# A change to a kernel

A Trainium2 kernel in Tile. Each change is traced through the code before it is run; then its result is given, and at the end why.

## The inputs

From the reference program:

~~~python
D_MODEL = 1024
BATCH = 1
SEQ = 512
DEPTH = 1
N_META = 16
BLOCK_Q = 128
DIFF_HEADS = 8
DIFF_HEAD_DIM = 64
DIFF_V_DIM = 2 * DIFF_HEAD_DIM
DIFF_QK = DIFF_HEADS * 2 * DIFF_HEAD_DIM
DIFF_WIDTH = DIFF_HEADS * DIFF_V_DIM
SB_HEADS = 16
SB_HEAD_DIM = 64
SB_WIDTH = SB_HEADS * SB_HEAD_DIM
IN_SIZES = [DIFF_QK, DIFF_QK, DIFF_WIDTH, DIFF_WIDTH,
            SB_WIDTH, SB_WIDTH, SB_WIDTH, SB_WIDTH,
            D_MODEL, D_MODEL]
IN_OFFSETS = [int(v) for v in np.cumsum(IN_SIZES)[:-1]]
N_IN = int(sum(IN_SIZES))
DN_ALPHA = (2.0 * DEPTH) ** 0.25
DN_BETA = (8.0 * DEPTH) ** -0.25
LN_EPS = 1e-5
RMS_EPS = 1e-5
kernel_name = 'hybrid_diffattn_stickbreaking_gated_merge'
_drawn_inputs = setup_inputs
def setup_inputs(seed: int = 0) -> dict:
    key = jax.random.key(seed)
    ks = jax.random.split(key, 14)
    f32 = jnp.float32
    x = jax.random.normal(ks[0], (BATCH, SEQ, D_MODEL), f32)
    meta_tokens = jax.random.normal(ks[1], (N_META, D_MODEL), f32)
    emb_ln_g = 1.0 + 0.02 * jax.random.normal(ks[2], (D_MODEL,), f32)
    emb_ln_b = 0.02 * jax.random.normal(ks[3], (D_MODEL,), f32)
    col_scale = np.concatenate([np.full((n,), DN_BETA if i in (2, 6) else 1.0, np.float32)
                                for i, n in enumerate(IN_SIZES)])
    w_in = jax.random.normal(ks[4], (DEPTH, D_MODEL, N_IN), f32) * (D_MODEL ** -0.5) * jnp.asarray(col_scale)
    b_gate = 0.01 * jax.random.normal(ks[5], (DEPTH, 2, D_MODEL), f32)
    diff_lambda = 0.1 * jax.random.normal(ks[6], (DEPTH, 4, DIFF_HEAD_DIM), f32)
    diff_subln_g = 1.0 + 0.02 * jax.random.normal(ks[7], (DEPTH, DIFF_V_DIM), f32)
    w_br_diff = jax.random.normal(ks[8], (DEPTH, DIFF_WIDTH, D_MODEL), f32) * (DIFF_WIDTH ** -0.5) * DN_BETA
    w_br_sb = jax.random.normal(ks[9], (DEPTH, SB_WIDTH, D_MODEL), f32) * (SB_WIDTH ** -0.5) * DN_BETA
    w_out = jax.random.normal(ks[10], (DEPTH, D_MODEL, D_MODEL), f32) * (D_MODEL ** -0.5) * DN_BETA
    ln_g = 1.0 + 0.02 * jax.random.normal(ks[11], (DEPTH, D_MODEL), f32)
    ln_b = 0.02 * jax.random.normal(ks[12], (DEPTH, D_MODEL), f32)
    return {'x': x, 'meta_tokens': meta_tokens, 'emb_ln_g': emb_ln_g, 'emb_ln_b': emb_ln_b,
            'w_in': w_in, 'b_gate': b_gate, 'diff_lambda': diff_lambda, 'diff_subln_g': diff_subln_g,
            'w_br_diff': w_br_diff, 'w_br_sb': w_br_sb, 'w_out': w_out, 'ln_g': ln_g, 'ln_b': ln_b}
def setup_inputs(seed=0):
    import zlib
    import numpy as np
    out = dict(_drawn_inputs(seed))
    spreads = {}
    factors = {'meta_tokens': 4.293,
     'emb_ln_g': 2.765,
     'emb_ln_b': 2.734,
     'b_gate': 34.679,
     'diff_lambda': 5.519,
     'diff_subln_g': 34.807,
     'ln_g': 7.984,
     'ln_b': 8.168}
    for name, (base, spread) in spreads.items():
        noise = np.random.default_rng([zlib.crc32(name.encode()), seed]).standard_normal(out[name].shape)
        drawn = base * np.exp(spread * noise) if base else spread * noise
        out[name] = __import__('jax').numpy.asarray(drawn.astype(out[name].dtype))
    for name, factor in factors.items():
        out[name] = (out[name] * factor).astype(out[name].dtype)
    return out
~~~

## The kernel

This version passes the check below. Parts that the changes do not touch are left out, as marked.

~~~python
from contextlib import ExitStack
import concourse.bass as bass
import concourse.tile as tile
from concourse import mybir
from concourse.bass import ds, ts
from concourse.masks import make_identity
from concourse._compat import with_exitstack
F32 = mybir.dt.float32
F32R = mybir.dt.float32r
BF16 = mybir.dt.bfloat16
AF = mybir.ActivationFunctionType
ALU = mybir.AluOpType
PSUM = bass.MemoryType.PSUM
P = 128
D = 1024
KT = D // P
S = 512
M = 16
L = M + S
NB = S // P
H2 = L // 2
EPS = 1e-5
LAM_INIT = 0.8 - 0.6
DN_ALPHA = 2.0 ** 0.25
NKEY = [M + P * (i + 1) for i in range(NB)]
AOFF = [0, 256, 640, 1152]
AW = 1792
ZOFF = [0, 144, 416, 816]
ZW = 1344
# ... lines 30 to 37 stand in the diff
def hybrid_block_kernel(ctx: ExitStack, tc: tile.TileContext, x, meta, emb_g, emb_b, w_in, b_gate,
                        diff_lambda, subln_g, w_br_d, w_br_s, w_out, ln_g, ln_b, out):
    nc = tc.nc
    v, s, g, pe = nc.vector, nc.scalar, nc.gpsimd, nc.tensor
    w_in = w_in[0].rearrange("(k p) n -> p k n", p=P)
    w_br_d = w_br_d[0].rearrange("(k p) n -> p k n", p=P)
    w_br_s = w_br_s[0].rearrange("(k p) n -> p k n", p=P)
    w_out = w_out[0].rearrange("(k p) n -> p k n", p=P)
    const = ctx.enter_context(tc.tile_pool(name="const", bufs=1))
    hpool = ctx.enter_context(tc.tile_pool(name="hT", bufs=1))
    wpool = ctx.enter_context(tc.tile_pool(name="w", bufs=3))
    ypool = ctx.enter_context(tc.tile_pool(name="y", bufs=1))
    gpool = ctx.enter_context(tc.tile_pool(name="g", bufs=6))
    dram = ctx.enter_context(tc.tile_pool(name="dram", bufs=1, space=bass.MemoryType.DRAM))
    early = ExitStack()
    apool = early.enter_context(tc.tile_pool(name="a", bufs=3))
    pj = ctx.enter_context(tc.tile_pool(name="pj", bufs=3, space=PSUM))
    psc = ctx.enter_context(tc.tile_pool(name="psc", bufs=2, space=PSUM))
    ptp = ctx.enter_context(tc.tile_pool(name="ptp", bufs=2, space=PSUM))
    pav = ctx.enter_context(tc.tile_pool(name="pav", bufs=1, space=PSUM))
    UNITS = [("d", h) for h in range(8)] + [("s", p) for p in range(8)]
    seq = [("qd", 0), ("qd", 1), ("kd", 0), ("vd", 0)]
    for u, (kind, n) in enumerate(UNITS):
        if u + 1 < len(UNITS):
            other, i = UNITS[u + 1]
# ... lines 63 to 70 stand in the diff
    items, names, loads = [], [], []
    for n, (kind, i) in enumerate(seq):
        if kind in ("BD", "BS", "wd", "ws"):
            if kind[0] == "B":
                tiles = [(w_br_d if kind == "BD" else w_br_s)[:, :, ts(2 * i + m, P)] for m in range(2)]
            else:
                tiles = [w_in[:, :, ds(COL[x + kind[1]] + i * P, P)] for x in "kv"]
            (a11, a12), (a21, a22) = [[w[:, ts(k, 4)] for k in range(2)] for w in tiles]
            ring = "rawa" if kind[0] == "B" else "rawk"
            o = len(loads)
            if ring == "rawa":
                loads += [(a11, None, "raw"), (a21, (a11,), ring), (a21, (a22,), ring), (a12, None, "raw"), (a22, None, "raw")]
                items += [o, o + 1, (o + 2, o), o + 3, o + 2, o + 4, (None, o + 3)]
            else:
                loads += [(a11, None, "raw"), (a21, (a11,), ring), (a21, (a22, a11), ring), (a12, None, "raw"),
                          (a21, (a22,), ring), (a22, None, "raw")]
                items += [o, o + 1, o + 2, o + 3, o + 4, o + 5, (o + 2, o + 3)]
        elif n < 4:
            items += [None, None]
        else:
            c = COL[kind] + i * P
            items += [len(loads), len(loads) + 1]
            loads += [(w_in[:, ts(k, 4), c:c + P], None, "raw") for k in range(2)]
        names += [(kind, i)] * (len(items) - len(names))
    for c in range(2):
        loads += [(w_out[:, k, ts(c, 512)], None, "raw") for k in range(KT)]
    WOUT = len(loads) - 2 * KT
    left = [0] * len(loads)
    for item in items:
        for l in item if isinstance(item, tuple) else [item]:
# ... lines 101 to 104 left out
    raw0 = ypool.tile([P, 4, KT, P], F32, tag="ys", name="raw0")
    raws, second, split, sums, later = {}, {}, [], {}, []
    rings = {"raw": (6, []), "rawk": (5, []), "rawa": (4, [])}
    sum_loads, other_loads = [[l for l, x in enumerate(loads) if (x[2] == "rawk") == y] for y in (True, False)]
    state = {"h": 0, "n": 0, "ahead": 4}
    pools = {"raw": wpool}
    def first_load(n):
        kind, i = seq[n]
        nc.sync.dma_start(raw0[:, n], w_in[:, :, ds(COL[kind] + i * P, P)])
    def fetch(most=99):
        for order in (sum_loads, other_loads):
            while order and most:
# ... lines 117 to 123 left out
                if more is not None:
# ... lines 125 to 127 left out
                    else:
                        for n in range(len(more)):
                            later.append((state["n"] + 3 + 3 * n, lambda l=l: added(l)))
                        later.sort(key=lambda x: x[0])
                raws[l] = raw
                log.append(order.pop(0))
                most -= 1
    def added(l):
        if second.get(l):
            placed(second[l].pop(0), ORDERED[3:])
# ... lines 138 to 148 left out
    def hi(h):
        assert len(split) == h
        item = items[h]
        assert not second.get(item)
        raw = raw0[:, h // 2, ts(h % 2, 4)] if item is None else sums.pop(h) if isinstance(item, tuple) else raws[item]
        wh, wl = [wpool.tile([P, 4, P], F32R, tag=w, name=w, bufs=6) for w in ("wh", "wl")]
        split.append((raw, wh, wl))
        s.copy(wh, raw)
# ... lines 157 to 171 left out
    def take(kind, i, count=2):
        h = state["h"]
        assert names[h:h + count] == [(kind, i)] * count, (names[h:h + count], kind, i)
# ... lines 175 to 185 left out
    def placed(work, engines=ORDERED):
        ins = nc.cur_bb.bb.instructions
        n = len(ins)
        work()
        for e in engines:
            new = next((i for i in ins[n:] if i.engine == e), None)
            old = next((ins[m] for m in range(n - 1, max(n - 400, 0), -1) if ins[m].engine == e), None)
            if new is not None and old is not None:
                follow(new, old)
    def keep_order(first, engines=ORDERED):
        before = {}
# ... lines 197 to 246 left out
    hTh = hpool.tile([P, KT, 48 + L], F32R, tag="hTh", name="hTh")[:, :, 48:]
    hTl = hpool.tile([P, KT, 48 + L], F32R, tag="hTl", name="hTl")[:, :, 48:]
# ... lines 249 to 269 left out
    def rstd(i, shift=False):
# ... lines 271 to 273 left out
        if shift:
            nmr[i] = rp.tile([P, 1], F32, tag="nmr", name="nmr")
            g.tensor_tensor(nmr[i], mv[:, 0:1], negone, op=ALU.mult)
            g.tensor_tensor(nmr[i], nmr[i], rs, op=ALU.mult)
    def norm_s(i, o):
        s.activation(xns[i][:, o], xts[i][:, o], AF.Identity, scale=xrs[:, i:i + 1], bias=nmr[i])
    def norm_v(i, o):
        v.tensor_scalar(xns[i][:, o], xts[i][:, o], xmv[:, i, 0:1], xrs[:, i:i + 1], op0=ALU.subtract, op1=ALU.mult)
# ... lines 282 to 284 left out
    A0 = [[apool.tile([P, S], F32R, tag=f"A{c}", name=f"A{c}") for c in range(2)] for n in range(2)]
# ... lines 286 to 289 left out
    def q_lo(n):
        for c, own, _ in reversed(HEADS):
            v.scalar_tensor_tensor(A0[n][c][HI], pss[n][own], 0.125, A0[n][0][own].bitcast(F32), op0=ALU.mult,
# ... lines 293 to 299 left out
    def pair_of(name, dtype=F32, n=L):
# ... lines 301 to 307 left out
    def scaled(b, k, eng=s):
# ... lines 309 to 311 left out
        else:
            v.tensor_scalar(o, i, cols[:, k:k + 1], cols[:, 8 + k:9 + k], op0=ALU.mult, op1=ALU.add)
    def query(n, o, w, k):
        pe.matmul(pss[n][:, ds(o, w)], raw0[:, n, k, :], hF[k][:, ds(M + o, w)], start=(k == 0), stop=(k == KT - 1))
    HALF = slice(M, M + 256), slice(M + 256, L)
    def high(half, k, copy):
        copy(hTh[:, k, HALF[half]], hF[k][:, HALF[half]])
# ... lines 319 to 328 left out
    def norm0():
        norm_v(0, X0)
        norm_s(0, X1)
        s.copy(cols[:, :16], av0[:, :16])
    def mnorm():
        v.tensor_scalar(mn, mt, mmv[:, 0:1], mrs, op0=ALU.subtract, op1=ALU.mult)
# ... lines 335 to 340 left out
    def meta():
        o = hM
        tmv = tm[:, :KT * M].rearrange("p (k m) -> p k m", k=KT)
        v.tensor_tensor(o, tmv, cols[:, 0:8].unsqueeze(2).to_broadcast([P, KT, M]), op=ALU.mult)
# ... lines 345 to 352 left out
    def lam0():
        for c in range(2):
            v.tensor_tensor_reduce(lscr, lamb[:, 2 * c, :], lamb[:, 2 * c + 1, :], 1.0, 0.0, ALU.mult, ALU.add,
# ... lines 356 to 360 left out
    steps = dict(a=scaled, d=lambda b, k: scaled(b, k, v), x=lambda b, k: query(0, P * b, P, k),
                 y=lambda h, k: query(1, 256 * h, 256, k), s=lambda h, k: high(h, k, s.copy),
                 h=lambda h, k: high(h, k, v.tensor_copy), l=low, N=norms, S=stat)
    steps["t"] = lambda i, j: turn(i, tps[i // 2], range(2 * j, 2 * j + 2))
    steps["F"] = fill
    steps["H"], steps["L"] = lambda n, c: hi(2 * n + c), lambda n, c: lo(2 * n + c)
    words = dict(lam0=lam0, lam1=lam1, lam2=lam2, hm=lambda: s.copy(hTh[:, :, :M], hM), lm=low_meta, norm0=norm0, mnorm=mnorm, mturn=mturn, meta=meta, more=more_banks,
                 m0=lambda: stats(4, 0), m1=lambda: stats(4, 1), mr=lambda: rstd(4))
    def order(text):
        for step in text.split():
            if step in words:
                words[step]()
            else:
                steps[step[0]](*map(int, step[1:]))
# ... lines 375 to 387 left out
    s.copy(cols[:, 16:33], tm[:, 128:145])
    s.mul(g08, cols[:, 32:33], 1.0 - LAM_INIT)
    start.close()
    def proj_tok(res, kind, i):
        n = take(kind, i)
        ps = pj.tile([P, 512], F32, tag="pj", name="ps")
        for k in range(KT):
            if k % 4 == 0:
                prep(n + k // 4 + state["ahead"])
            _, wh, wl = split[n + k // 4]
            pe.matmul(ps, wh[:, k % 4, :], hTh[:, k, M:], start=(k == 0), stop=False)
            pe.matmul(ps, wh[:, k % 4, :], hTl[:, k, M:], start=False, stop=False)
            pe.matmul(ps, wl[:, k % 4, :], hTh[:, k, M:], start=False, stop=(k == KT - 1))
            if k < KT - 1:
                yield 0.64
        res.append(ps)
    def proj_pos(res, kind, i):
        n = take(kind, i)
        for c in range(2):
            ps = pj.tile([P, 512], F32, tag="pj", name="ps")
            if n > 4:
                prep(n + c + state["ahead"])
            for k in range(KT):
                _, wh, wl = split[n + k // 4]
                for m, (a, b) in enumerate(((wh, hTh), (wh, hTl), (wl, hTh))):
                    pe.matmul(ps[:, :H2], a[:, k % 4, :], b[:, k, ts(c, H2)], start=(k == 0 and m == 0),
                              stop=(k == KT - 1 and m == 2))
                if k < KT - 1:
                    yield 0.33
            res.append(ps)
            if c == 0:
                yield 0.33
    def gate(n, j, y, store=None):
        res = []
        yield from proj_tok(res, "g" + n, j)
        sg = gpool.tile([P, S], F32, tag="sg", name="sg")
        s.activation(sg, res[0], AF.Sigmoid)
        v.tensor_tensor(sg, res[0], sg, op=ALU.mult)
        y = y()
        g.tensor_tensor(y, sg, y, op=ALU.mult)
# ... lines 428 to 433 stand in the diff
        yield from proj_tok(res, "m" + "ds"[c], j)
        if t is None:
            t = gpool.tile([P, S], F32, tag="sg", name=f"sm{c}")
        s.activation(t, res[0], AF.Sigmoid, bias=cols[:, 16 + 8 * c + j:17 + 8 * c + j])
        sm[c, j] = t
        yield 0.64
    def run(proj, steps=()):
        steps, now = sorted(steps, key=lambda x: x[0]), 0.0
        for part in proj:
            for dt in part:
                now += dt
                while steps and steps[0][0] <= now:
                    steps.pop(0)[1]()
        for _, step in steps:
            step()
    with tc.tile_pool(name="att", bufs=1) as ap:
        apads = []
        for n in range(2):
            a = ap.tile([P, AW], F32, name=f"apad{n}")
            for i in range(NB):
                g.memset(a[:, AOFF[i] + NKEY[i]:(AOFF + [AW])[i + 1]], 0.0)
            apads.append(a)
        tails = {}
        v4d = ap.tile([P, P], F32R, name="v4d")
        v4s = ap.tile([P, 4, 64], F32R, name="v4s")
        for n in ("d", 0, 1):
            tails[n] = (v4d if n == "d" else v4s[:, 2 * n:2 * n + 2].rearrange("p c d -> p (c d)"),
                        ap.tile([P, 32], F32R, name=f"a4{n}"))
        for t in (v4d, v4s, *(tails[n][1] for n in tails)):
            g.memset(t.bitcast(F32), 0.0)
        E = [ap.tile([P, ZW], F32, name=f"e{c}") for c in range(2)]
        diag, staged = [], []
        K = [ap.tile([P, 2, L], F32R, name=f"k{c}") for c in range(2)]
        for c in range(2):
            g.memset(K[c][HI, 1, :].bitcast(F32), 0.0)
        def stage_q(unit, kind, n):
            res = []
            yield from proj_tok(res, "q" + kind, n)
            ps = res[0]
            A = [apool.tile([P, S], F32R, tag=f"A{c}", name=f"A{c}") for c in range(2)]
            low = gpool.tile([P, S], F32R, tag="sg", name="low")
            s.activation(A[0], ps, AF.Copy, scale=0.125)
            v.scalar_tensor_tensor(low, ps, 0.125, A[0].bitcast(F32), op0=ALU.mult, op1=ALU.subtract)
            for o, src in ((A[1][LO], A[0][HI]), (A[1][HI], low[HI]), (A[0][HI], low[LO])):
                nc.sync.dma_start(o.bitcast(F32), src.bitcast(F32))
            unit["A"] = A
            yield 0.64
        def stage_k(unit, kind, n, direct=False):
            pss = []
            proj = proj_pos(pss, "k" + kind, n)
            for m in range(2):
                while len(pss) == m:
                    yield next(proj, 0.33)
                o, ps = ts(m, H2), pss[m][:, :H2]
                if direct:
                    s.copy(K[0][LO, 0, o], ps[LO])
                    v.tensor_tensor(K[0][LO, 1, o], ps[LO], K[0][LO, 0, o].bitcast(F32), op=ALU.subtract)
                    s.copy(K[0][HI, 0, o], ps[LO])
                    s.copy(K[1][HI, 0, o], ps[HI])
                    v.tensor_tensor(K[1][LO, 1, o], ps[HI], K[1][HI, 0, o].bitcast(F32), op=ALU.subtract)
                    s.copy(K[1][LO, 0, o], ps[HI])
                    continue
                t = ap.tile([P, 2, H2], F32R, tag="ks", name="ks", bufs=2)
                s.copy(t[:, 0], ps)
                v.tensor_tensor(t[:, 1], ps, t[:, 0].bitcast(F32), op=ALU.subtract)
                staged.append((o, t))
        def store_k():
            for o, t in staged:
                for c, own, _ in HEADS:
                    nc.sync.dma_start(K[c][LO, :, o].bitcast(F32), t[own].bitcast(F32))
                    nc.sync.dma_start(K[c][HI, 0, o].bitcast(F32), t[own, 0].bitcast(F32))
            staged.clear()
        def stage_v(unit, kind, n):
            pss = []
            proj = proj_pos(pss, "v" + kind, n)
            vT = ap.tile([P, L], F32, tag="vT", name="vT")
            for m in range(2):
                while len(pss) == m:
                    yield next(proj, 0.33)
                s.copy(vT[:, ts(m, H2)], pss[m][:, :H2])
            unit["vT"] = vT
        def input_sums(k):
            g.tensor_copy(hP[k][:, :, :M], hM[:, k:k + 5:4])
            b11, b12, b21, b22 = [hP[k][:, m, ts(n, H2)] for m in range(2) for n in range(2)]
            v.tensor_tensor(b22, b12, b22, op=ALU.subtract)
            v.tensor_tensor(b12, b11, b12, op=ALU.subtract)
            v.tensor_tensor(b11, b22, b11, op=ALU.subtract)
            v.tensor_tensor(b21, b11, b21, op=ALU.add)
            h, l = tS[0][:, k:k + 5:4], pair_of("tl", F32R)
            s.copy(h, hP[k])
            v.tensor_tensor(l, hP[k], h.bitcast(F32), op=ALU.subtract)
            tL.append(l)
        def stage_kv(unit, kind, n):
            i = take("w" + kind, n, 7)
            x, z, y = [pj.tile([P, 512], F32, tag="pj", name="q")[:, :H2] for m in range(3)]
# ... lines 529 to 535 stand in the diff
                prep(i + q + state["ahead"])
                _, wh, wl = split[i + q]
                bh, bl, m, half = of[b]
                for k in range(4):
                    h, l = bh[:, m + k, ts(half, H2)], bl[m + k][:, ts(half, H2)]
                    for j, (a, b) in enumerate(((wh, h), (wh, l), (wl, h))):
                        pe.matmul(bank, a[:, k, :], b, start=start and k == 0 and j == 0,
                                  stop=k == 3 and j == 2, skip_group_check=not start)
                    yield 0.36
            def keys(m, src):
                t = ap.tile([P, 2, H2], F32R, tag="ks", name="ks", bufs=2)
                s.copy(t[:, 0], src)
                v.tensor_tensor(t[:, 1], src, t[:, 0].bitcast(F32), op=ALU.subtract)
                staged.append((ts(m, H2), t))
            yield from product(0, x, 0)
            s.copy(u, x)
            yield from product(1, z, 5)
            s.copy(z7, z)
            yield from product(2, x, 4, False)
            s.copy(vT[:, :H2], x)
            yield from product(3, y, 1)
            v.tensor_tensor(u, y, u, op=ALU.add)
            keys(0, u)
            yield from product(4, x, 3, False)
            v.tensor_tensor(vT[:, H2:], z7, x, op=ALU.subtract)
            yield from product(5, z, 6, False)
            v.tensor_tensor(vT[:, :H2], z, vT[:, :H2], op=ALU.subtract)
            unit["vT"] = vT
            yield from product(6, x, 2, False)
            keys(1, x)
            store_k()
        def values(unit, kind):
            vT = unit["vT"]
            tv = ptp.tile([P, 512], F32, tag="tp", name="tv")
            for j in range(4):
                pe.transpose(tv[:, ts(j, P)], vT[:, ts(j, P)], ident)
# ... lines 572 to 574 left out
            pe.transpose(t4, vT[:, 512:528], ident)
            if kind == "d":
                V = V.rearrange("p (c j d) -> p c j d", c=2, j=4)
                V = [V[:, c] for c in range(2)]
                s.copy(V[0][:, :3, :], tvv[:, :3, :])
                v.tensor_tensor(V[1][:, :3, :], tvv[:, :3, :], V[0][:, :3, :].bitcast(F32), op=ALU.subtract)
                vf = ap.tile([P, P], F32, tag="vf", name="vf")
                s.copy(vf, tvv[:, 3, :])
                v4 = tails["d"][0]
                s.copy(v4[:M], t4)
                s.copy(v4[32:32 + M], t4)
                v.tensor_tensor(v4[64:64 + M], t4, v4[:M].bitcast(F32), op=ALU.subtract)
                unit["V"] = V, vf
            else:
                V = V.rearrange("p (j c d) -> p j c d", j=4, c=4)
                for h, l, src in ((V[:, :, 0:4:3], V[:, :, 1:3], tvv.rearrange("p j (c d) -> p j c d", c=2)),
                                  (v4s[:M, 0:4:3], v4s[:M, 1:3], t4.rearrange("p (c d) -> p c d", c=2))):
                    s.copy(h, src)
                    v.tensor_tensor(l, src, h.bitcast(F32), op=ALU.subtract)
                s.copy(v4s[32:32 + M, 0:4:3], t4.rearrange("p (c d) -> p c d", c=2))
                unit["V"] = [V[:, :, 2 * c:2 * c + 2].rearrange("p j c d -> p j (c d)") for c in range(2)]
        def logits(A, K, i):
            nk, q = NKEY[i], A[:, ts(i, P)]
            for k0, n in [(0, nk)] if nk <= 512 else [(0, H2), (H2, H2)]:
# ... lines 599 to 601 left out
                yield ps, k0, n
        def transposed(ta, a, head):
# ... lines 604 to 608 left out
            def split(t, w, n, o=0):
                h = ap.tile([P, w], F32R, tag=f"ah{n}", name=f"ah{n}")
                l = ap.tile([P, w], F32R, tag=f"al{n}", name=f"al{n}")
                s.copy(h, t[:, o:o + w])
                v.tensor_tensor(l, t[:, o:o + w], h.bitcast(F32), op=ALU.subtract)
                return h, l
            def part0():
                t0 = ptp.tile([P, 512], F32, tag="tp", name="t0")
                for i in range(4):
                    full(t0, i * P, i, 0)
                ta[0] = split(t0, 512, 0)
            def part1():
                t1 = ptp.tile([P, 512], F32, tag="tp", name="t1")
                strip(t1, 0, 0)
                strip(t1, 416, 3, rot=False)
                for i in range(1, 4):
                    full(t1, 32 + (i - 1) * P, i, 1)
                ta[1] = split(t1, 416, 1)
                a4, t4 = tails[head][1], t1[:M, 416:448]
                s.copy(a4[:M], t4)
                if head == "d":
                    s.copy(a4[64:64 + M], t4)
                v.tensor_tensor(a4[32:32 + M], t4, a4[:M].bitcast(F32), op=ALU.subtract)
            def part2():
# ... lines 633 to 638 left out
                ta[2] = split(t2, 288, 2)
                if head == "d":
                    ta[3] = ap.tile([P, 160], F32, tag="ah3", name="af3")
                    s.copy(ta[3], t2[:, 288:448])
                else:
                    ta[3] = split(t2, 160, 3, 288)
            return [part0, part1, part2]
        biases = []
        def d_scores(unit, h):
            A = unit["A"]
            bias = ap.tile([P, L], F32, tag="bias", name="bias", bufs=2)
            if h == 0:
                g.iota(bias, pattern=[[-1, L]], base=400, channel_multiplier=1, allow_small_or_imprecise_dtypes=True)
                g.affine_select(bias, bias, pattern=[[-1, L]], compare_op=ALU.is_ge, fill=1e30, base=400,
                                channel_multiplier=1)
            g.tensor_scalar(bias, biases[-1] if h else bias, 0.5 if h else -0.5, None, op0=ALU.mult)
            biases.append(bias)
            a = apads[h % 2]
            mn = ap.tile([P, NB, 2, 2], F32, tag="mn", name="mn", bufs=2)
            zs = ap.tile([P, NB, 2], F32, tag="zs", name="zs", bufs=2)
            rz = ap.tile([P, NB, 2], F32, tag="rz", name="rz", bufs=2)
            for i in reversed(range(NB)):
                nk = NKEY[i]
                e = [E[c][:, ZOFF[i]:ZOFF[i] + nk] for c in range(2)]
                for c in range(2):
                    m = mn[:, i, c, :]
                    for n, (ps, k0, use) in enumerate(logits(A[c], K[c], i)):
                        if n == 1:
                            yield
                        b0 = 384 - P * i + k0
                        v.tensor_tensor_reduce(e[c][:, k0:k0 + use], ps[:, :use], bias[:, b0:b0 + use], -1.0, 3e38,
                                               ALU.add, ALU.min, m[:, n:n + 1])
                    if nk > 512:
                        v.tensor_tensor(m[:, 0:1], m[:, 0:1], m[:, 1:2], op=ALU.min)
                    s.activation(e[c], e[c], AF.Exp, scale=-1.0, bias=m[:, 0:1], accum_out=zs[:, i, c:c + 1])
                    if c == 0:
                        yield
                r = rz[:, i, :]
                v.reciprocal(r, zs[:, i, :])
                v.tensor_scalar(r[:, 1:2], r[:, 1:2], nlam, None, op0=ALU.mult)
                v.tensor_scalar(e[0], e[0], r[:, 0:1], None, op0=ALU.mult)
                v.scalar_tensor_tensor(a[:, AOFF[i]:AOFF[i] + nk], e[1], r[:, 1:2], e[0], op0=ALU.mult, op1=ALU.add)
                yield
        def d_values(unit, ta):
            (vh, vl), vf = unit["V"]
            v4, a4 = tails["d"]
            av = pav.tile([P, 512], F32, tag="av", name="av")
            unit["av"] = av
            pe.matmul(av, vh[:, 0, :], ta[0][0], start=True, stop=False)
            pe.matmul(av[:, QOFF[3]:], vf, ta[3], start=False, stop=False)
            pe.matmul(av[:, QOFF[4]:], v4, a4, start=False, stop=False)
            for j in range(1, 3):
                o = av[:, QOFF[j]:]
                pe.matmul(o, vh[:, j, :], ta[j][0], start=False, stop=False)
                pe.matmul(o, vh[:, j, :], ta[j][1], start=False, stop=False)
                pe.matmul(o, vl[:, j, :], ta[j][0], start=False, stop=False)
            pe.matmul(av, vh[:, 0, :], ta[0][1], start=False, stop=False)
            pe.matmul(av, vl[:, 0, :], ta[0][0], start=False, stop=True)
            sq = ap.tile([P, S], F32, tag="sq", name="sq")
            s.activation(sq, av, AF.Square)
            sqh = gpool.tile([P, S], F32R, tag="sg", name="sqh")
            sql = gpool.tile([P, S], F32R, tag="sg", name="sql")
            s.copy(sqh, sq)
            g.tensor_tensor(sql, sq, sqh.bitcast(F32), op=ALU.subtract)
            unit["sq"] = sqh, sql
        def d_norm(unit, h):
            av, sq = unit["av"], unit["sq"]
            ms = ptp.tile([P, 512], F32, tag="tp", name="ms")
            pe.matmul(ms, onesm, sq[0], start=True, stop=False)
            pe.matmul(ms, onesm, sq[1], start=False, stop=True)
            r = ap.tile([P, S], F32, tag="sq", name="r")
# ... lines 710 to 716 left out
            y = gpool.tile([P, S], F32, tag="sg", name="yd")
            v.scalar_tensor_tensor(y, av, g08, r, op0=ALU.mult, op1=ALU.mult)
            nc.sync.dma_start(kept["d"][h], y)
        def s_scores(unit, c, first):
            A = unit["A"]
            a = apads[c]
            sg, om = E
            for i in reversed(range(NB)):
                nk, z0 = NKEY[i], ZOFF[i]
                for n, (ps, k0, use) in enumerate(logits(A[c], K[c], i)):
                    if n == 1:
                        yield
                    o = ds(z0 + k0, use)
                    s.activation(om[:, o], ps[:, :use], AF.Sigmoid, scale=-1.0)
                    behind("act", first)
                    s.activation(sg[:, o], ps[:, :use], AF.Sigmoid)
                    behind("act", first)
                rev = om[:, z0:z0 + nk][:, ::-1]
                v.tensor_tensor_scan(rev, rev, diag[0][:, L - nk:][:, ::-1], 0.0, ALU.mult, ALU.max)
                v.tensor_tensor(a[:, ds(AOFF[i], nk - 1)], sg[:, ds(z0, nk - 1)], om[:, ds(z0 + 1, nk - 1)],
                                op=ALU.mult)
                yield
        def s_values(unit, c, p, ta):
            V = unit["V"]
            v4, a4 = tails[c]
            own, oth = ((LO, HI), (HI, LO))[c]
            av = pav.tile([P, 512], F32, tag="av", name="av")
            pe.matmul(av, V[c][:, 0, :], ta[0][0], start=True, stop=False)
            pe.matmul(av[:, QOFF[4]:], v4, a4, start=False, stop=False)
            for j in range(1, 4):
                o = av[:, QOFF[j]:]
                pe.matmul(o, V[c][:, j, :], ta[j][0], start=False, stop=False)
                pe.matmul(o, V[c][:, j, :], ta[j][1], start=False, stop=False)
            pe.matmul(av, V[c][:, 0, :], ta[0][1], start=False, stop=True)
            half = ap.tile([P, S], F32, tag="sq", name="half")
            s.copy(half[own], av[oth])
            s.copy(unit["y"][own], av[own])
            placed(lambda: g.dma_start(unit["y"][own], half[own], accum_op=ALU.add), ORDERED[3:])
        def keys_values(unit, kind, n):
            if UNITS.index((kind, n)) >= SEVEN:
                return [stage_kv(unit, kind, n)]
            return [stage_k(unit, kind, n), stage_v(unit, kind, n)]
        def spread(gen, t0, dt, count):
# ... lines 760 to 766 stand in the diff
        for half in range(2):
            prep(8 + half)
        run([stage_v(units[0], *UNITS[0])])
        keep_order(first)
        pending = []
        for u, (kind, n) in enumerate(UNITS):
            unit = units[u]
            if u + 4 == SEVEN:
                pools["rawk"] = ap
            last = u + 1 == len(UNITS)
            proj = [] if last else keys_values(units[u + 1], *UNITS[u + 1])
            if u + 2 < len(UNITS):
                proj.append(stage_q(units[u + 2], *UNITS[u + 2]))
            steps = pending + [(0.6, lambda unit=unit: values(unit, kind))]
# ... lines 781 to 797 stand in the diff
                    diag.append(ap.tile([P, L], F32, tag="bias", name="diag", bufs=2))
                    g.memset(diag[0], 0.0)
                    g.tensor_copy(diag[0][:, L - P:], ident)
                    for a in apads:
                        for i in range(NB):
                            g.memset(a[:, ds(AOFF[i] + NKEY[i] - 1, 1)], 0.0)
                if last:
                    ydT = [pair_of("ydT", n=S) for k in range(4)]
                    ydT = [ydT[k % 4][:, k // 4, :] for k in range(8)]
                    ysT = ypool.tile([P, 8, S], F32, tag="ys", name="ysT")
                    ysT = [ysT[:, k, :] for k in range(8)]
                    unit["y"] = ysT[7]
                    def fill_in(y, of):
                        placed(lambda: nc.sync.dma_start(y, of), [mybir.EngineType.SP])
                    fill_in(ydT[7], kept["d"][7])
                    for m, (y, of) in enumerate(((ydT, "gd"), (ysT, "gs"))):
                        for j in range(7):
                            steps.append((1.3 + 1.5 * (7 * m + j), lambda o=y[j], x=kept[of][j]: fill_in(o, x)))
# ... lines 816 to 825 stand in the diff
                    parts = transposed(ta, apads[c], c)
                    steps += [(7.0 + 6.5 * c + 0.7 * m, f) for m, f in enumerate(parts)]
                    steps.append((10.5 + 6.5 * c, lambda c=c, ta=ta: s_values(unit, c, n, ta)))
            run(proj, steps)
    early.close()
    first = len(nc.cur_bb.bb.instructions)
    lp = ctx.enter_context(tc.tile_pool(name="late", bufs=1))
    lr = ctx.enter_context(tc.tile_pool(name="later", bufs=2))
    pools["rawa"] = lp
    LEFT, RIGHT = ts(0, 256), ts(1, 256)
    def operands(y):
        gh, gl = [lp.tile([P, 7, 4, 256], F32R, tag=n, name=n) for n in ("gh", "gl")]
        def part(i):
            a, b = y[i], y[i + 4]
            t = lp.tile([P, 4, 256], F32, tag="tmp", name="t", bufs=2)
            v.tensor_tensor(t[:, 0, :], a[:, LEFT], a[:, RIGHT], op=ALU.subtract)
            v.tensor_tensor(t[:, 2, :], a[:, RIGHT], b[:, RIGHT], op=ALU.subtract)
            v.tensor_tensor(t[:, 1, :], t[:, 2, :], a[:, LEFT], op=ALU.subtract)
            v.tensor_tensor(t[:, 3, :], t[:, 1, :], b[:, LEFT], op=ALU.add)
            for o, src in ((slice(0, 1), a[:, LEFT].unsqueeze(1)), (slice(1, 3), b.rearrange("p (a n) -> p a n", a=2)),
                           (slice(3, 7), t)):
                s.copy(gh[:, o, i, :], src)
                v.tensor_tensor(gl[:, o, i, :], src, gh[:, o, i, :].bitcast(F32), op=ALU.subtract)
        return (gh, gl), [lambda i=i: part(i) for i in range(4)]
    def pair(kind, p, G, t, done):
        h = take(kind, p, 7)
        gh, gl = G
        of = [(pj, "pj")] * 3 if p % 2 == 0 else [(psc, "sc"), (psc, "sc"), (ptp, "tp")]
        x, z, y = [pool.tile([P, 512], F32, tag=tag, name="q")[:, :256] for pool, tag in of]
        tmp = lp.tile([P, 4, 256], F32, tag="tmp", name="t", bufs=2)
        u, z7, w = c11, c22, c21 = [tmp[:, n, :] for n in range(3)]
        def product(q, bank, n, start=True):
            prep(h + q + state["ahead"])
            _, wh, wl = split[h + q]
            for k in range(4):
                for m, (a, b) in enumerate(((wh, gh), (wh, gl), (wl, gh))):
                    pe.matmul(bank, a[:, k, :], b[:, n, k, :], start=start and k == 0 and m == 0, stop=k == 3 and m == 2,
                              skip_group_check=not start)
                yield 0.35
        yield from product(0, x, 0)
        s.copy(u, x)
        yield from product(1, z, 5)
        s.copy(z7, z)
        yield from product(2, x, 4, False)
        s.copy(w, x)
        yield from product(3, y, 1)
        v.tensor_tensor(c11, y, u, op=ALU.add)
        yield from product(4, x, 3, False)
        v.tensor_tensor(c22, z7, x, op=ALU.subtract)
        v.tensor_tensor(t[0][:, LEFT], t[0][:, LEFT], c11, op=ALU.mult)
        v.tensor_tensor(t[1][:, RIGHT], t[1][:, RIGHT], c22, op=ALU.mult)
        yield from product(5, z, 6, False)
        v.tensor_tensor(c21, z, w, op=ALU.subtract)
        v.tensor_tensor(t[1][:, LEFT], t[1][:, LEFT], c21, op=ALU.mult)
        done(1)
        yield from product(6, x, 2, False)
        v.tensor_tensor(t[0][:, RIGHT], x, t[0][:, RIGHT], op=ALU.mult)
        done(0)
    MD = [sm[0, j] if j < 3 else lp.tile([P, S], F32, tag="td", name="td", bufs=5) for j in range(8)]
    G, parts = operands(ydT)
    early_ms = [gpool.tile([P, S], F32, tag="sg", name="sm1") for j in range(2)]
    run([merge_gate(0, j, MD[j]) for j in range(3, 8)] + [merge_gate(1, j, early_ms[j]) for j in range(2)],
        [(3.5 + 7.5 * i, f) for i, f in enumerate(parts)])
    for p in range(4):
        run([pair("BD", p, G, MD[2 * p:2 * p + 2], lambda m: None)])
    ss = [pair_of("ss", n=S) for j in range(3)]
    MS = early_ms + [t[:, j, :] for t in ss for j in range(2)]
    G, parts = operands(ysT)
    run([merge_gate(1, j, MS[j]) for j in range(2, 7)], [(0.3 + 5.5 * i, f) for i, f in enumerate(parts)])
    MH = [None] * KT
    ML = ypool.tile([P, KT, S], F32R, tag="ys", name="ml")
    def rounded(j):
        pool, tag, bufs = (gpool, "sg", 6) if j < 3 else (lp, "td", 5)
        MH[j] = pool.tile([P, S], F32R, tag=tag, name="mh", bufs=bufs)
        s.copy(MH[j], MS[j])
    def rest(j):
        v.tensor_tensor(ML[:, j, :], MS[j], MH[j].bitcast(F32), op=ALU.subtract)
    def merged(j):
# ... lines 904 to 908 left out
        later.append((state["n"] + wait, lambda: rounded(j)))
        later.append((state["n"] + wait + 1, lambda: rest(j)))
        later.sort(key=lambda x: x[0])
    def split_out(c, k):
        l = WOUT + c * KT + k
        raw = raws[l].rearrange("p a b -> p (a b)")
        s.copy(WO[c][0][:, k, :], raw)
# ... lines 916 to 921 left out
    for p in range(4):
        steps = []
        if p == 3:
            run([merge_gate(1, 7, MS[7])], [(4.4, further)])
            WO = [[hpool.tile([P, KT, 512], F32R, tag=f"hT{x}", name=f"wo0{x}") for x in "hl"]]
            steps = [(0.8 + 1.6 * k, lambda k=k: split_out(0, k)) for k in range(5)]
        run([pair("BS", p, G, MS[2 * p:2 * p + 2], lambda m, p=p: merged(2 * p + m))], steps)
# ... lines 929 to 939 left out
    def residual(t, c):
        hr = hrs[t][c]
        v.scalar_tensor_tensor(hr, hr, xmv[:, t, 0:1], vec["eg", c], op0=ALU.subtract, op1=ALU.mult)
        v.scalar_tensor_tensor(hr, hr, xrs[:, t:t + 1], vec["eb", c], op0=ALU.mult, op1=ALU.add)
# ... lines 944 to 950 left out
    WO.append([lp.tile([P, KT, 512], F32R, tag=f"g{x}", name=f"wo1{x}") for x in "hl"])
# ... lines 952 to 959 left out
    for c in range(2):
        for t in range(NB):
            st, final = sts[t], t == NB - 1
            for o, w in [(0, 256), (256, 256)] if final and c else [(0, 512)]:
# ... lines 964 to 968 left out
                for n, (k, (m, w)) in enumerate(products):
                    pe.matmul(ps, MH[k][:, ts(t, P)] if m == "h" else ML[:, k, ts(t, P)], WO[c]["hl".index(w)][:, k, r],
                              start=(n == 0), stop=(n == 3 * KT - 1))
                if o == 0:
                    for work in MEANWHILE[NB * c + t]:
                        work()
# ... lines 975 to 977 left out
                v.scalar_tensor_tensor(hr[:, r], hr[:, r], DN_ALPHA, ps, op0=ALU.mult, op1=ALU.add)
# ... lines 979 to 987 left out
            def shift(c, o, w):
                a = hrs[t][c][:, ds(o, w)]
                v.scalar_tensor_tensor(a, a, mv[:, 0:1], lgb[0][:, ds(512 * c + o, w)], op0=ALU.subtract, op1=ALU.mult)
            def scale(c, o, w):
                a = hrs[t][c][:, ds(o, w)]
                v.scalar_tensor_tensor(a, a, rs, lgb[1][:, ds(512 * c + o, w)], op0=ALU.mult, op1=ALU.add)
# ... lines 994 to 1008 left out
def kernel(**inputs):
# ... lines 1010 to 1012 left out
    from concourse import mybir as _mybir
    from concourse.bass_utils import run_bass_kernel_spmd as _run
    nc = _bacc.Bacc("TRN2", target_bir_lowering=False, num_devices=1)
    arrays, args = {}, []
    for name in _INS:
        a = _np.ascontiguousarray(inputs[name])
        arrays[f"in_{name}_dram"] = a
        args.append(nc.dram_tensor(f"in_{name}_dram", a.shape, _mybir.dt.from_np(a.dtype), kind="ExternalInput").ap())
    for i, (shape, dtype) in enumerate(_OUTS):
        dt = _mybir.dt.from_np(_np.dtype(dtype))
        args.append(nc.dram_tensor(f"out_{i}_dram", shape, dt, kind="ExternalOutput").ap())
# ... lines 1024 to 1028 left out
~~~

## The check

Each version is built for the chip and then run in the instruction-level simulator with its race detector on. The run must end, and the outputs must be finite and agree with the reference within bounds. A version can fail by a data race, a semaphore race, a deadlock, NaN or inf, wrong values, a read of memory that it has not written, or a refusal by the build. The simulator fills memory that was never written with NaN and refuses most reads of bytes that still belong to an earlier tile. Tile gives a tile its slot at its first write; tiles of one tag take their slots in the order in which the code first writes them, while other ready work may be reordered; a deadlock over slots is found when the kernel is built.

## Change 1, to the kernel above

~~~diff
--- before.py
+++ after.py
@@ -30,8 +30,9 @@
 COL = dict(qd=0, kd=1024, vd=2048, gd=3072, qs=4096, ks=5120, vs=6144, gs=7168, md=8192, ms=9216)
 ORDERED = [mybir.EngineType.PE, mybir.EngineType.DVE, mybir.EngineType.Activation, mybir.EngineType.Pool]
 WARM = 14
-SEVEN = 8
-TD = (0.85, 11.0, 14.5)
+SEVEN = 5
+TD = [(0.85, 11.0, 14.5), (0.95, 13.0, 16.5)]
+GATE_AT = {4: 0, 5: 1, 6: 2, 7: 3, 8: 4, 10: 5, 12: 6}
 QOFF = [0, 96, 224, 352, 480]
 LO, HI = slice(0, 64), slice(64, 128)
 @with_exitstack
@@ -63,8 +64,10 @@
             seq += [(x + other, i) for x in ("w" if u + 1 >= SEVEN else "kv")]
             if u + 2 < len(UNITS):
                 seq.append(("q" + UNITS[u + 2][0], UNITS[u + 2][1]))
+            if u in GATE_AT:
+                seq.append(("gd", GATE_AT[u]))
             if kind == "s":
-                seq += [("gd", n), ("gs", n)]
+                seq.append(("gs", n))
     seq += [("gd", 7), ("md", 0), ("md", 1), ("md", 2), ("gs", 7)]
     seq += [("md", j) for j in range(3, 8)] + [("ms", 0), ("ms", 1)] + [("BD", p) for p in range(4)]
     seq += [("ms", j) for j in range(2, 7)] + [("BS", p) for p in range(3)] + [("ms", 7), ("BS", 3)]
@@ -428,6 +431,26 @@
         if store is not None:
             nc.sync.dma_start(store, y)
         yield 0.64
+    def raw_gate(j, store):
+        res = []
+        yield from proj_tok(res, "gd", j)
+        t = gpool.tile([P, S], F32, tag="sg", name="gr")
+        s.copy(t, res[0])
+        nc.sync.dma_start(store, t)
+        yield 0.64
+    def late_gate(ap, y, projected, store):
+        t = []
+        def load():
+            t.extend(gpool.tile([P, S], F32, tag="sg", name=x) for x in ("gr", "yd"))
+            nc.sync.dma_start(t[0], projected)
+            nc.sync.dma_start(t[1], y)
+        def work():
+            sg = ap.tile([P, S], F32, tag="sq", name="sg")
+            s.activation(sg, t[0], AF.Sigmoid)
+            v.tensor_tensor(t[0], t[0], sg, op=ALU.mult)
+            g.tensor_tensor(t[1], t[0], t[1], op=ALU.mult)
+            nc.sync.dma_start(store, t[1])
+        return load, work
     sm = {}
     def merge_gate(c, j, t=None):
         res = []
@@ -529,7 +552,7 @@
             if not kvt:
                 kvt.append(pair_of("kvt"))
             u, z7 = kvt[0][:, 0, :H2], kvt[0][:, 0, H2:]
-            vT = kvt[0][:, 1, :] if UNITS.index((kind, n)) % 2 == 0 else ap.tile([P, L], F32, tag="vT", name="vT")
+            vT = kvt[0][:, 1, :] if (UNITS.index((kind, n)) - SEVEN) % 2 == 0 else ap.tile([P, L], F32, tag="vT", name="vT")
             of = [(hTh, [hTl[:, k] for k in range(KT)], m, n) for m, n in ((0, 0), (4, 0), (4, 1))]
             of += [(tS[0], [tL[k % 4][:, k // 4] for k in range(KT)], m, n) for m, n in ((0, 1), (0, 0), (4, 1), (4, 0))]
             def product(q, bank, b, start=True):
@@ -760,7 +783,7 @@
             return [(t0 + dt * m, lambda: next(gen)) for m in range(count)]
         units = [{} for _ in UNITS]
         tS, tL, kvt = [], [], []
-        kept = {x: [dram.tile([P, S], F32, name=f"{x}{j}") for j in range(8)] for x in ("d", "gd", "gs")}
+        kept = {x: [dram.tile([P, S], F32, name=f"{x}{j}") for j in range(8)] for x in ("d", "r", "gd", "gs")}
         for n in range(2):
             units[n]["A"] = A0[n]
         run([stage_k(units[0], *UNITS[0], True)], [(2.7, then)])
@@ -781,17 +804,19 @@
             pending = []
             if u + 1 < SEVEN:
                 steps.append((9.2, store_k))
-            if u + 4 in (SEVEN + 1, SEVEN + 2):
+            if u in range(SEVEN - 5, SEVEN - 1):
                 if not tS:
                     tS.append(ypool.tile([P, KT, L], F32R, tag="ys", name="tS"))
-                for m in range(2):
-                    steps.append((5.0 + 6.0 * m, lambda k=2 * (u + 3 - SEVEN) + m: placed(lambda: input_sums(k))))
+                steps.append((8.0, lambda k=u + 5 - SEVEN: placed(lambda: input_sums(k))))
+            if u in GATE_AT:
+                proj.append(raw_gate(GATE_AT[u], kept["r"][GATE_AT[u]]))
             if kind == "d":
                 ta = {}
-                steps += spread(d_scores(unit, n), 0.0, TD[0], 10)
+                dt, t0, t1 = TD[u in GATE_AT]
+                steps += spread(d_scores(unit, n), 0.0, dt, 10)
                 parts = transposed(ta, apads[n % 2], "d")
-                steps += [(TD[1] + 0.7 * m, f) for m, f in enumerate(parts)]
-                steps.append((TD[2], lambda: d_values(unit, ta)))
+                steps += [(t0 + 0.7 * m, f) for m, f in enumerate(parts)]
+                steps.append((t1, lambda: d_values(unit, ta)))
                 pending = [(3.0 if n < 7 else 5.8, lambda unit=unit, n=n: d_norm(unit, n))]
             else:
                 if n == 0:
@@ -816,10 +841,9 @@
                     proj += [gate("d", n, lambda: ydT[7]), merge_gate(0, 0), merge_gate(0, 1), merge_gate(0, 2),
                              gate("s", n, lambda: ysT[7])]
                 else:
-                    yd, unit["y"] = [gpool.tile([P, S], F32, tag="sg", name=x) for x in ("yd", "ys")]
-                    nc.sync.dma_start(yd, kept["d"][n])
-                    proj += [gate("d", n, lambda yd=yd: yd, kept["gd"][n]),
-                             gate("s", n, lambda unit=unit: unit["y"], kept["gs"][n])]
+                    unit["y"] = gpool.tile([P, S], F32, tag="sg", name="ys")
+                    steps += zip((12.0, 24.0), late_gate(ap, *(kept[x][n] for x in ("d", "r", "gd"))))
+                    proj.append(gate("s", n, lambda unit=unit: unit["y"], kept["gs"][n]))
                 for c in range(2):
                     ta = {}
                     steps += spread(s_scores(unit, c, n == 0), (2.0 + 4.3 * c) if n == 0 else 4.4 * c, 0.85, 5)
~~~

### Trace

**1. The diff, hunk by hunk.**
- Constants: `SEVEN` 8→5, `TD` becomes two triples, `GATE_AT` is new.
- `seq`: the `gd` entries move from s units to units 4–8, 10 and 12. The `w` kinds begin at unit 5, so `"wd"` appears for d heads 5–7.
- `raw_gate` and `late_gate` are new: gpool tag `sg` (6 slots), ap tag `sq`, DRAM tiles `r0..r7`.
- `stage_kv`: the parity that chooses `vT` is now counted from `SEVEN`.
- `kept` gains `"r"`.
- `input_sums` moves to u=0..3, one call each at 8.0. `raw_gate` is appended to `proj`, and d timings come from `TD[u in GATE_AT]`.
- s units: the `yd` load and d gate are replaced by `late_gate`.

**2. Does `seq` agree with the order of `take`?**
- For u=4, `seq` gives `("wd",5)`, `("qd",6)`, `("gd",0)`; `proj` is `stage_kv(5)`, `stage_q(6)`, `raw_gate(0)`.
- For u=8 it gives `ws 1`, `qs 2`, `gd 4`, `gs 0`; `proj` adds raw_gate before `gate("s")`.
- For u=9 there is no `gd` in either.
- For u=14, `ws 7` then `gs 6`; no query, since u+2 is 16.
- u=15 appends nothing in the loop, and the tail `("gd",7)`, md 0–2, `("gs",7)` matches the `last` branch.

The assertion in `take` holds throughout.

**3. Is `"wd"` handled?** Item building has `if kind in ("BD", "BS", "wd", "ws")` and uses `COL[x + kind[1]] + i * P`, so head 5 reads columns 1024+640 and 2048+640, 128 wide. `take("w" + kind, n, 7)` meets seven items. `stage_kv` puts (offset, `[P,2,H2]`) in `staged`, which its own `store_k` then stores, and leaves `unit["vT"]` with L columns: the same entries and `vT` that `stage_k` and `stage_v` make. `values` for kind d reads only `vT`. The computed quantity is unchanged.

**4. Are the sums ready?** `stage_kv(5)` runs in u=4. `range(SEVEN - 5, SEVEN - 1)` is 0..3, with k = u+5−5 = 0,1,2,3, so `tL` gets four entries in order and `tS` all eight k slots (`k:k+5:4`). The step at 8.0 always runs inside its own unit, as leftovers run at the end of `run`. `tL[k % 4][:, k // 4]` then indexes correctly.

**5. Can `tS` take its slot in u=0?** Tag `ys` of `ypool` has bufs=1, and `raw0` holds it. `raw0` serves items None, h=0..7, and `query`. The last of these, v of unit 0 (h=6,7), must be split before `run([stage_v(units[0], ...)])`, whose matmuls use `split`. That run precedes the loop, so every `raw0` access is traced before `tS` is first written at u=0, 8.0. The next `ys` tile, `ysT`, comes at u=15, after `stage_kv(15)` in u=14. No circle.

**6. `input_sums` overwrites `hP` in place; does anyone still need it?** The printed readers of `hF` are `query`, `high` and the set-up steps, all before the loop. Projections use `hTh` and `hTl`. The relation of `hF` to `hP`, `then`, and `pair_of` are left out. On the printed lines nothing in the loop but `input_sums` itself reads the old contents, and Tile orders earlier readers as WAR.

**7. Parity and `kvt`.** Unit 5 now uses `kvt[:,1]`, 6 uses ap `vT`, and so on to 15, which uses `kvt` where it used to use `vT`. Question: at u=15, `fill_in(ydT[7], ...)` writes a `pair_of` tile before `values` reads `kvt` at 0.6. Could `ydT` need the slot of `kvt`? If they share a tag, four `tl` tiles and `kvt` were live together, so at least five slots exist. The `tl` tiles have their last read in u=14, freeing four for the four `ydT` pairs. `kvt` is not needed until `ss`, after the loop. The slot code is left out, but no wait on `kvt` is forced.
Adjacent units: `stage_kv` of the next unit writes `u` and `z7` in `kvt[:,0]`, disjoint from `kvt[:,1]`.

**8. Is K overwritten too early?** `store_k` sits at the end of `stage_kv`, after 7·4·0.36=10.08. `d_scores` needs 2+2+2+4=10 nexts; with dt 0.95 the last is at 8.55, before 10.08. For u=0..3, dt 0.85 gives 7.65 against the step at 9.2, and `u + 1 < SEVEN` covers exactly units 1–4. s unit 8 ends its scores at 2+4.3+3.4=9.7, still earlier. Readers precede the overwrite in trace order.

**9. Gated d timing.** Transposes fall at 13.0–14.4 and `d_values` at 16.5; the unit lasts 10.08+5.12+5.12≈20.3. `d_norm` runs at 3.0 of the next unit (5.8 in u=8), before the next `av` tile. The one `pav` slot is released in order. `x, z, y` fill the three `pj` slots and later `pj` tiles wait only on traced readers.

**10. Data through DRAM.** `r[j]` is written at u=4,5,6,7,8,10,12 for j=0..6 and read at u=8+j = 8..14. The closest cases are j=5 (10→13) and j=6 (12→14). For j=0 it is 4→8. `d[n]` is written in u=n+1, long before u=8+n. `gd[n]` is stored at the end of u=8+n and filled in u=15. All are Tile DRAM tiles, so completion is tracked; the Trainium skill's page on DMA says queue order alone would not order them, but Tile supplies the waits.

**11. `late_gate` order and legality.** `zip((12.0, 24.0), (load, work))` gives load first. Without raw_gate a unit lasts about 20.3, so `work` runs as a leftover; with it, at about 24.2. The result is p·sigmoid(p)·yd, as in `gate`. The Pool multiply has both inputs in SBUF, which respects the rule that GpSimd cannot touch PSUM; `raw_gate` copies PSUM with ScalarE before the DMA.

**12. `sg` slots.** A raw s unit writes, in order: ys (10.5), gr, yd (12.0), low (~14.6–15.2), raw gr (~19.7), sg (~24.8): six. Next unit's ys, gr and yd need slots freed by earlier tiles, whose last readers (`work`, the store after the gate) are traced earlier. In gated d units yd, low, sqh, sql, gr likewise free before their seventh successor. No tile waits on a later-traced reader.

**13. `sq` slot (bufs 1).** In an s unit: half at 10.5, half at 17, then `sg` in `work`. Each earlier tile's readers (the accumulating DMA, the multiply) are traced first. In u=8, d_norm's `r` at 5.8 precedes. The s gate multiply (19.7 or later) follows both `s_values` halves.

**14. Prefetch.** `pools["rawk"] = ap` now happens at u=1, with the first `stage_kv` in u=4: the same lead as before. The assert on `second` depends on left-out lines of `fetch`; no printed line breaks it or the assert on `split`. No new SBUF tag appears.

**15. Weighing.** No fault was found. The riskiest new access is `tS` claiming the slot of `raw0` at u=0, closed by `run([stage_v(units[0], *UNITS[0])])` before the loop. The remaining risk is the hidden prefetch and `pair_of` code. The forecast is a pass.

Verdict before the run: it passes the check (chance of passing: 77 in 100).

### Result

The version read memory that it had not written, or went out of bounds.

~~~text
RuntimeError: Attempt to read data for sbuf tensor ys_6241 (id: 886) accessed memory that's potentially conflicting with
  - ys_5357 (line 844, id: 759)
~~~

## Trying a fix

The message names two `ys` tiles of tag `sg`: the read is for `ys_6241`, and `ys_5357`, made at line 844, still owns bytes there. Steps 11 and 13 hold the s gate multiply to 19.7 or later, but u=14 has no `stage_q` and no raw gate. Its `stage_kv` lasts 7·4·0.36=10.08 and the seven yields of `proj_tok` add 4.48, so `gate("s")` reads `unit["y"]` after 14.56. `s_values` for c=1, which writes the HI half, stands at 10.5+6.5=17.0. Removing the d gate from `proj` took away the 5.12 that covered this. Units 8 to 13 reach 19.68 or more and u=15 reaches 24.96. The repair must trace c=1 earlier in u=14; this one keeps it after c=0's `s_values`, whose `ah` and `al` tiles have one slot.

~~~diff
--- before.py
+++ after.py
@@ -849,6 +849,7 @@
                     steps += spread(s_scores(unit, c, n == 0), (2.0 + 4.3 * c) if n == 0 else 4.4 * c, 0.85, 5)
                     parts = transposed(ta, apads[c], c)
-                    steps += [(7.0 + 6.5 * c + 0.7 * m, f) for m, f in enumerate(parts)]
-                    steps.append((10.5 + 6.5 * c, lambda c=c, ta=ta: s_values(unit, c, n, ta)))
+                    gap = 3.8 if u + 2 == len(UNITS) else 6.5
+                    steps += [(7.0 + gap * c + 0.7 * m, f) for m, f in enumerate(parts)]
+                    steps.append((10.5 + gap * c, lambda c=c, ta=ta: s_values(unit, c, n, ta)))
             run(proj, steps)
     early.close()
~~~

In u=14 the c=1 transposes move to 10.8, 11.5 and 12.2 and its `s_values` to 14.3. That step runs when the count reaches 14.56, before the gate resumes, so both halves of `ys` are written first. The c=1 scores end at 7.8, and c=0's readers at 10.5 come before the reused `ah`, `al`, `av` and `half` slots. No tile is added. A fault in u=15 or later, hidden by this one, is the main risk; a pass is likely. Chance of passing: 86 in 100.

The patched version passed the check.

The pass confirms that u=14 was where the check failed. The patched version was not run on a chip. The patch cures the fault: c=1's `s_values` at 14.3 now precedes the multiply, traced after 14.56. It keeps the whole change and gives up only projection work between the two halves in u=14. One detail of the cause is false: "Steps 11 and 13 hold the s gate multiply to 19.7": step 11 gives only a unit length. The "must" of the repair is too strong as well: tracing the s gate's multiply after the 17.0 step would give the same order.

## Why change 1 failed

Rule, from the code: `run` fires a step once the projections' summed time reaches it, or after the last projection if it never does. A read inside a projection therefore follows a timed write only where the sum before the read reaches the time of the write. In the failing version's u=14 the 17.0 step was such a leftover.

Before the change, `gate("d", n, ...)` ran first and gave 10.08+5.12+4.48=19.68.

By the code a chip would be harmed: Tile orders the later write behind the early read, so stale bytes are multiplied and stored in `kept["gs"][6]` (not run).

The trace in hindsight. Step 13 failed: "The s gate multiply (19.7 or later) follows both `s_values` halves." That holds only where a `stage_q` or another gate runs before the s gate.

Step 2 had already written "no query, since u+2 is 16" for u=14, and step 1 had noted that the d gate was replaced, but the two were never combined. Summing `proj` for u=14 up to the multiply and comparing it with `10.5 + 6.5 * c` needs printed lines only.

Step 11's "Without raw_gate a unit lasts about 20.3" is false there too: u=14 lasts 10.08+5.12=15.2. That does no damage to `work`, which runs as a leftover.

Step 12's account of the next unit's slots rests on the six `sg` tiles it counts for a raw s unit. It leaves out the s units before u=15 without raw_gate: 9, 11 and 13 write only five, and u=14 only four. Its six is also one short for u=8, where `d_norm` of head 7 writes a `yd` of tag `sg` at 5.8, before ys. The patched version leaves those counts as they were and passed.

To carry over. When a change removes, shortens or moves a projection, or retimes a step, in a schedule whose steps fire at fixed times, re-add the summed time for every unit, above all the last ones that lack a stage, and compare each read with the step that writes its bytes.
